# A change to a kernel

A Trainium2 kernel in Tile for eight cores. Each change is traced through the code before it is run; then its result is given, and at the end why.

## The inputs

From the reference program:

~~~python
D_MODEL = 1024
BATCH = 1
SEQ = 256
DEPTH = 2
N_MIXERS = 2
N_GLA = (DEPTH + 1) // 2
N_FOX = DEPTH // 2
N_DENSE = (DEPTH + 1) // 2
N_MOE = DEPTH // 2
GLA_HEADS = 4
GLA_DK = D_MODEL // 2
GLA_DV = D_MODEL
GLA_HK = GLA_DK // GLA_HEADS
GLA_HV = GLA_DV // GLA_HEADS
GLA_GATE_RANK = 16
GLA_GATE_TAU = 16.0
GLA_CHUNK = 64
GLA_IN_DIM = 2 * GLA_DK + 2 * GLA_DV + GLA_GATE_RANK
FOX_HEAD_DIM = 64
FOX_HEADS = D_MODEL // FOX_HEAD_DIM
FOX_Q_BLOCK = 128
FOX_IN_DIM = 4 * D_MODEL + FOX_HEADS
FOX_FORGET_BIAS = 3.0
D_FF = 7 * D_MODEL // 2
N_EXPERTS = 8
TOP_K = 2
EPS = 1e-6
kernel_name = "hybrid_gla_fox_moe_adaln"
_drawn_inputs = setup_float32
def setup_float32(seed: int = 0) -> dict:
    key = jax.random.key(0)
    ks = jax.random.split(key, 24)
    D = D_MODEL
    f32 = jnp.float32
    def nrm(k, shape, fan_in, s=1.0):
        return (s * fan_in ** -0.5) * jax.random.normal(k, shape, f32)
    def rn(k, shape):
        return jax.random.normal(k, shape, f32)
    return {
        "x": rn(ks[0], (BATCH, SEQ, D)),
        "c": rn(ks[1], (BATCH, D)),
        "ada_w": nrm(ks[2], (DEPTH, D, 6 * D), D, 0.5),
        "ada_b": 0.02 * rn(ks[3], (DEPTH, 6 * D)),
        "norm_gain": 1.0 + 0.1 * rn(ks[4], (DEPTH, 2, D)),
        "gla_w_in": nrm(ks[5], (N_GLA, D, GLA_IN_DIM), D),
        "gla_w_gate_up": nrm(ks[6], (N_GLA, GLA_GATE_RANK, GLA_DK), GLA_GATE_RANK),
        "gla_b_gate": 0.1 * rn(ks[7], (N_GLA, GLA_DK)),
        "gla_o_norm": 1.0 + 0.1 * rn(ks[8], (N_GLA, GLA_HV)),
        "gla_w_out": nrm(ks[9], (N_GLA, GLA_DV, D), GLA_DV),
        "fox_w_in": nrm(ks[10], (N_FOX, D, FOX_IN_DIM), D),
        "fox_b_f": FOX_FORGET_BIAS + 0.1 * rn(ks[11], (N_FOX, FOX_HEADS)),
        "fox_q_norm": 1.0 + 0.1 * rn(ks[12], (N_FOX, FOX_HEAD_DIM)),
        "fox_k_norm": 1.0 + 0.1 * rn(ks[13], (N_FOX, FOX_HEAD_DIM)),
        "fox_w_out": nrm(ks[14], (N_FOX, D, D), D),
        "ffn_w_gate": nrm(ks[15], (N_DENSE, D, D_FF), D),
        "ffn_w_up": nrm(ks[16], (N_DENSE, D, D_FF), D),
        "ffn_w_down": nrm(ks[17], (N_DENSE, D_FF, D), D_FF),
        "moe_w_router": nrm(ks[18], (N_MOE, D, N_EXPERTS), D),
        "moe_b_router": 0.01 * rn(ks[19], (N_MOE, N_EXPERTS)),
        "moe_w_gate": nrm(ks[20], (N_MOE, N_EXPERTS, D, D_FF), D),
        "moe_w_up": nrm(ks[21], (N_MOE, N_EXPERTS, D, D_FF), D),
        "moe_w_down": nrm(ks[22], (N_MOE, N_EXPERTS, D_FF, D), D_FF),
    }
def setup_float32(seed=0):
    import zlib
    import numpy as np
    out = dict(_drawn_inputs(seed))
    spreads = {}
    factors = {'gla_b_gate': 5.359,
     'fox_b_f': 8.0,
     'fox_q_norm': 8.0,
     'fox_k_norm': 8.0,
     'moe_b_router': 15.473}
    for name, (base, spread) in spreads.items():
        noise = np.random.default_rng([zlib.crc32(name.encode()), seed]).standard_normal(out[name].shape)
        drawn = base * np.exp(spread * noise) if base else spread * noise
        out[name] = __import__('jax').numpy.asarray(drawn.astype(out[name].dtype))
    for name, factor in factors.items():
        out[name] = (out[name] * factor).astype(out[name].dtype)
    return out
def setup_inputs():
    return {k: jnp.asarray(v).astype(jnp.bfloat16) for k, v in setup_float32(0).items()}
~~~

## The kernel

This version passes the check below. Parts that the changes do not touch are left out, as marked.

~~~python
import concourse.bass as bass
import concourse.tile as tile
from concourse import mybir
from concourse.masks import make_identity
A = mybir.AluOpType
AF = mybir.ActivationFunctionType
AX = mybir.AxisListType.X
BF = mybir.dt.bfloat16
F32 = mybir.dt.float32
I32 = mybir.dt.int32
ET = mybir.EngineType
G = [list(range(8))]
EPS = 1e-6
def input_shard_spec():
    e = ("core_a", "core_b", "hbm")
    return {
        "c": (None, e),
        "ada_w": (None, e, None),
        "gla_w_out": (None, None, e),
        "fox_w_out": (None, None, e),
        "ffn_w_gate": (None, None, e),
        "ffn_w_up": (None, None, e),
# ... lines 23 to 27 left out
def kernel(tc, ins, outs):
    nc = tc.nc
    out = outs[0]
    V, S, P, T = nc.vector, nc.scalar, nc.gpsimd, nc.tensor
# ... lines 32 to 41 left out
    ):
        CH = 14336
# ... lines 44 to 48 left out
        def big():
            return B.tile([128, 8, 272], BF, name="big")
        def mm():
            return MM.tile([128, 512], F32, name="mm")
        def f1k(shape=(128, 256), dt=F32):
            return F.tile(list(shape), dt, name="f1k")
        def h512():
            return H.tile([128, 256], BF, name="h512")
        def sm(shape, dt, name):
            return SM.tile(shape, dt, name=name)
        _e = [0]
        def tmpE(shape, dt, name, bytes_):
            t = W.tile(shape, dt, name=name, offset=oE + _e[0])
            _e[0] += (bytes_ + 31) // 32 * 32
            assert _e[0] <= 2 * CH
            return t
        _d = [0]
        def tmpD(shape, dt, name, bytes_):
            t = W.tile(shape, dt, name=name, offset=oD + _d[0])
            _d[0] += (bytes_ + 31) // 32 * 32
            assert _d[0] <= 4 * CH
            return t
        _a = [0]
        def tmpA(shape, dt, name, bytes_):
            t = AP_.tile(shape, dt, name=name, offset=_a[0])
            _a[0] += (bytes_ + 31) // 32 * 32
            assert _a[0] <= CH
            return t
        def after(inst, on):
            tc.add_manual_dep(inst.ins, on.ins.name,
                              mybir.DependencyInfo(mybir.DependencyClass.Sync, mybir.DependencyReason.DATA),
                              reason="paced load")
# ... lines 81 to 84 left out
        def mmw(n):
            t = mm()
            for _ in range(n):
                T.matmul(t[:], wrm[:].to_broadcast([128, 128]), wrm[:].to_broadcast([128, 512]), start=True, stop=True)
            return t
        def dummy(t, n):
            for _ in range(n):
                T.matmul(t[:], wrm[:].to_broadcast([128, 128]), wrm[:].to_broadcast([128, 512]), start=True, stop=True)
        def new_stream():
            streams[0] += 1
            return f"s{streams[0]}"
        def ld(out_, in_, eng=None):
            i = (eng or nc.sync).dma_start(out=out_, in_=in_)
            if gate[0] is not None:
                after(i, gate[0])
            return i
        def load_set(i):
            return S.add_instruction(mybir.InstLoadActFuncSet(
                name=nc.get_next_instruction_name(), act_func_set_id=i, ins=[], outs=[]))
        def col(ap):
            return ap.rearrange("o (p f) -> (o p) f", f=1)
# ... lines 106 to 143 left out
        def loads_gla():
            ld(wgla[:, :, 144:272], gsrc[:, :, bass.ds(hd * 128 + 512, 128)])
            ld(wgla[:, :, 272:528], gsrc[:, :, bass.ds(hd * 256 + 1024, 256)])
            ld(wgla[:, :, 528:656], gsrc[:, :, bass.ds(sp * 128 + 2048, 128)])
            ld(ong[:], col(ins["gla_o_norm"][0:1, bass.ds((sp % 2) * 128, 128)]))
            loads_ada(0, 3)
            ld(wgo[:], ins["gla_w_out"][0].rearrange("(p k) n -> p k n", p=128))
            ld(bfr[:], ins["fox_b_f"][0:1, bass.ds(sp * 2, 2)].to_broadcast([128, 2]))
            for i, nm in enumerate(("fox_q_norm", "fox_k_norm")):
                for hh in range(2):
                    ld(qkn[hh * 64:hh * 64 + 64, i:i + 1], col(ins[nm][0:1, :]))
        def loads_ada(lo, hi):
            for j in range(lo, hi):
                src = ins["ada_w"][0, :, 2048 + j * 2048:4096 + j * 2048] if j < 2 else ins["ada_w"][1, :, j * 2048 - 4096:j * 2048 - 2048]
                ld(adaB[:, j * 2048:j * 2048 + 2048], src)
        def loads_router():
            ld(wrn[:], ins["moe_w_router"][0].rearrange("(k p) e -> k (p e)", p=128))
            ld(wro[:], ins["moe_w_router"][0][bass.ds(sp * 128, 128), :])
            ld(brb[:], ins["moe_b_router"][0:1, :].to_broadcast([128, 8]))
        def loads_ffn(t, nm, h):
            ld(t[:, h * 4:h * 4 + 4], ins[nm][0].rearrange("(k p) n -> p k n", p=128)[:, h * 4:h * 4 + 4])
        def loads_ffn_d(h):
            ld(ffd[0:112, h * 2:h * 2 + 2], ins["ffn_w_down"][0].rearrange("(k p) n -> p k n", p=112)[:, h * 2:h * 2 + 2])
        def loads_fox():
            fsrc = ins["fox_w_in"][0].rearrange("(k p) n -> p k n", p=128)
            for j in range(4):
                ld(wfx[:, :, 2 + 128 * j:130 + 128 * j], fsrc[:, :, bass.ds(sp * 128 + 1024 * j, 128)])
# ... lines 171 to 174 left out
        def bulk(n):
            for q in range(done[0], min(done[0] + n, 80)):
                if q < 64:
# ... lines 178 to 180 left out
                    if k == 0:
                        lst[c] = W.tile([128, 8, 896], BF, name=f"wgu{w}{c}", offset=offs[c])
                    ld(lst[c][:, k:k + 1], src[c][:, k:k + 1, :])
                else:
                    c, k = divmod(q - 64, 4)
                    if k == 0:
                        wdt[c] = W.tile([128, 28, 256], BF, name=f"wd{c}", offset=o_wd[c])
                    for f0, f1 in ((0, 7),) if q < 79 else ((0, 4), (4, 7)):
                        ld(wdt[c][:, 7 * k + f0:7 * k + f1], dsrc[k][:, f0:f1, c * 256:(c + 1) * 256])
            done[0] = min(done[0] + n, 80)
# ... lines 191 to 204 left out
        P.affine_select(out=maskD[:], in_=maskD[:], pattern=[[1, 128]], compare_op=A.is_ge, fill=0.0, base=0, channel_multiplier=-1)
# ... lines 206 to 217 left out
        P.affine_select(out=mneg[:], in_=mneg[:], pattern=[[-1, 128]], compare_op=A.is_ge, fill=-1e30, base=0, channel_multiplier=1)
# ... lines 219 to 226 left out
        V.tensor_copy(cf[:], cr[:])
        S.activation(ce[:], cf[:], AF.Exp, scale=-1.0)
        V.tensor_scalar(ce[:], ce[:], 1.0, None, op0=A.add)
        V.reciprocal(ce[:], ce[:])
        V.tensor_mul(cond[:], cf[:], ce[:])
        mod = sm([128, 96], F32, "mod")
        def matvec(ps, wt, lo, hi):
            for i in range(lo, hi):
                T.matmul(ps[:, i:i + 1], wt[:, i * 128:(i + 1) * 128], cond[:], start=True, stop=True)
        def mods_send(ps, n, name):
            part = sm([128, n], F32, "part" + name)
            gate[0] = V.tensor_copy(part[:], ps[:, 0:n])
            allp = tmpE([128, 8, n], F32, "allp" + name, n * 32)
            with tc.collective(replica_groups=G, stream=new_stream(), shared_outs=[allp[:]], sems=1) as cc:
                inc = cc.remote_dma_broadcast_einops(allp[:], part[:], remote_sem=cc.sems[0], repeat="R p f -> S p R f")
                cc.wait_inc(cc.sems[0], inc, acquire=[allp[:]])
            return allp
        def mods_recv(allp, base, n):
            V.tensor_reduce(mod[:, base:base + n], allp[:].rearrange("p r f -> p f r"), axis=AX, op=A.add)
            V.tensor_add(mod[:, base:base + n], mod[:, base:base + n], abias[:, base:base + n])
        psA = mmw(9)
# ... lines 248 to 256 left out
        psg = TR.tile([128, 1024], BF, name="tr")
# ... lines 258 to 270 left out
        abias = gb[:, 32:128]
        S.activation(rs0[:], ssq0[:], AF.Ln, scale=1.0 / 1024, bias=epsb[:])
        S.activation(rs0[:], rs0[:], AF.Exp, scale=-0.5)
        dg = tmpA([128, 2, 128], BF, "dg", 512)
        for n in range(2):
# ... lines 276 to 283 left out
        def mkA(idx, layer, which):
            sc = mod[:, layer * 48 + which * 24 + 8: layer * 48 + which * 24 + 16]
            V.scalar_tensor_tensor(Aall[:, idx, :], sc, 1.0, gains[:, idx * 8:idx * 8 + 8], op0=A.add, op1=A.mult)
        mkA(0, 0, 0)
        hT = big()
        for dt_ in range(8):
            i_ = pxs[dt_ // 2][:, (dt_ % 2) * 256:(dt_ % 2) * 256 + 256]
            if dt_ % 2 == 0:
                V.tensor_scalar(hT[:, dt_, 0:256], i_, Aall[:, 0, dt_:dt_ + 1], mod[:, dt_:dt_ + 1], op0=A.mult, op1=A.add)
            else:
                S.activation(hT[:, dt_, 0:256], i_, AF.Identity, scale=Aall[:, 0, dt_:dt_ + 1], bias=mod[:, dt_:dt_ + 1])
        def proj(ps, wt, c0, x, n=256, m=128):
            for k in range(8):
                T.matmul(ps, wt[:, k, c0:c0 + m], x[:, k, 0:n], start=(k == 0), stop=(k == 7))
        def gt(name, dt=F32, w=256):
            return tmpA([128, w], dt, name, w * (4 if dt == F32 else 2))
        _a[0] = 0
        psl, psz, psq, psk = mm(), mm(), mm(), mm()
# ... lines 302 to 305 left out
        xtp = TR.tile([128, 1024], BF, name="tr")
# ... lines 307 to 317 left out
        S.activation(za[:], psz[:, 0:256], AF.Abs, bias=bgf[:])
        V.tensor_scalar(z[:], psz[:, 0:256], bgf[:], 0.0, op0=A.add, op1=A.min)
        S.activation(za[:], za[:], AF.Exp, scale=-1.0)
        S.activation(za[:], za[:], AF.Ln, bias=1.0)
        V.tensor_sub(z[:], z[:], za[:])
        bs = gt("bs")
        V.tensor_tensor_scan(bs[:], rst[:], z[:], 0.0, op0=A.mult, op1=A.add)
        eb, enb = gt("eb"), gt("enb")
        S.activation(eb[:], bs[:], AF.Exp, scale=1.0 / 16)
        S.activation(enb[:], bs[:], AF.Exp, scale=-1.0 / 16)
        vt = gt("vt", BF, 512)
        pvs = [mm(), mm()]
# ... lines 330 to 332 left out
        for n in range(2):
            S.copy(vt[:, n * 256:(n + 1) * 256], pvs[n][:, 0:256])
        qd, ki, ke, kE, q2 = gt("qd", BF), gt("ki", BF), gt("ke", BF), gt("kE", BF, 128), gt("q2", BF, 128)
        c4 = lambda t: t[:].rearrange("p (c t) -> p c t", c=4)
# ... lines 337 to 356 left out
        ktp = TR.tile([128, 1024], BF, name="tr")
        T.transpose(ktp[:, 0:128], kE[:], ident[:])
        kEt = gt("kEt", BF, 128)
        S.copy(kEt[:], ktp[:, 0:128])
        sr = gt("sr")
        S.activation(sr[:], psr[:, 0:256], AF.Exp, scale=-1.0)
        S.activation(sr[:], sr[:], AF.Ln, bias=1.0)
        V.tensor_copy(q2[:, 0:64], qd[:, 128:192])
# ... lines 365 to 369 left out
        U = gt("U", BF)
# ... lines 371 to 379 left out
        on = gt("on", BF)
        otp = TR.tile([128, 1024], BF, name="tr")
        for n in range(2):
            S.activation(junk[:, n * 256:n * 256 + 256], pos_[n][:, 0:256], AF.Square, accum_out=oss[:, n:n + 1])
        S.activation(ors[:], oss[:], AF.Ln, scale=1.0 / 256, bias=epsb[:])
        S.activation(ors[:], ors[:], AF.Exp, scale=-0.5)
        S.activation(sr[:], sr[:], AF.Exp, scale=-1.0)
        for n in range(2):
            sl = slice(n * 128, (n + 1) * 128)
# ... lines 389 to 394 left out
        def ag_send(g):
            ga = big()
            with tc.collective(replica_groups=G, stream=new_stream(), shared_outs=[ga[:, :, 0:256]], sems=1) as cc:
                inc = cc.remote_dma_broadcast_einops(ga[:, :, 0:256], g[:], remote_sem=cc.sems[0], repeat="R (q k) f -> S (R q) k f", sizes={"k": 8})
                cc.wait_inc(cc.sems[0], inc, acquire=[ga[:, :, 0:256]])
            return ga
# ... lines 401 to 405 left out
        def mods_own(lo, hi, a0, a1):
            o3 = mod[:].rearrange("p (j t) -> p j t", t=8)[:, lo:hi, bass.ds(pv, 1)]
            V.tensor_copy(own[:, lo:hi].unsqueeze(2), o3)
            for a in range(a0, a1):
                mkA(a, a // 2, a % 2)
            V.tensor_copy(Aown[:, a0:a1].unsqueeze(2), Aall[:, a0:a1, bass.ds(pv, 1)])
            V.tensor_copy(modb[:, lo * 8:hi * 8], mod[:, lo * 8:hi * 8])
        mods_recv(allpB, 16, 48)
        mods_own(0, 8, 1, 3)
        def residual(ps, gcol, xold):
            xn = f1k()
            V.scalar_tensor_tensor(xn[:], ps[:, 0:256], own[:, gcol:gcol + 1], xold[:], op0=A.mult, op1=A.add)
            return xn
        def spread_send(xn, aidx, bcol):
# ... lines 420 to 436 left out
        def rms_bcast(rg):
            p2 = mm()
            T.matmul(p2[:, 0:256], ones8[:], rg[:], start=True, stop=True)
            rb = f1k()
            S.activation(rb[:], p2[:, 0:256], AF.Ln, scale=1.0 / 1024, bias=epsb[:])
            S.activation(rb[:], rb[:], AF.Exp, scale=-0.5)
            return rb
        ps = mmw(12)
# ... lines 445 to 467 left out
        for m in range(4):
            pu, tu = mm(), tus[m % 2]
            proj(pu[0:112, 0:257], ffu, m * 112, xg, 257, 112)
            V.tensor_mul(tu[0:112], pu[0:112, 0:256], rb[0:112])
            V.scalar_tensor_tensor(actf[0:112, m, :], tu[0:112], pu[0:112, 256:257], tgs[m][0:112], op0=A.add, op1=A.mult)
        fsrc_ = big()
        pds = {}
        def down(s, ks):
            if s not in pds:
                pds[s] = mm() if s < 6 else [mm(), mm()]
            for k, j in [(k, j) for k in ks for j in range(2)] if s < 6 else [(k, j) for j in range(2) for k in ks]:
                if True:
                    T.matmul(pds[s][j][:, 0:256] if s == 6 else pds[s][:, j * 256:(j + 1) * 256], ffd[0:112, k, (s + j) * 128:(s + j + 1) * 128], actf[0:112, k, :],
                             start=(k == 0 and (j == 0 or s == 6)), stop=(k == 3 and (j == 1 or s == 6)))
            if s == 6:
                S.copy(fsrc_[:, 6, 0:256], pds[6][0][:, 0:256])
                gate[0] = V.tensor_copy(fsrc_[:, 7, 0:256], pds[6][1][:, 0:256])
            elif ks[-1] == 3:
                ev = V.tensor_copy if s % 4 == 0 else S.copy
                gate[0] = ev(fsrc_[:, s:s + 2, 0:256], pds[s][:].rearrange("p (a b) -> p a b", a=2))
        down(0, (0, 1, 2))
# ... lines 489 to 493 left out
        def a2a_send(src):
            dst = big()
            with tc.collective(replica_groups=G, stream=new_stream(), shared_outs=[dst[:, :, 0:256]], sems=1) as cc:
                inc = cc.remote_dma_broadcast_einops(dst[:, :, 0:256], src[:, :, 0:256], remote_sem=cc.sems[0], rearrange="R p S f -> S p R f")
                cc.wait_inc(cc.sems[0], inc, acquire=[dst[:, :, 0:256]])
            return dst
        def a2a_sum(dst, w):
            ps = mmw(w)
            for r in range(8):
                T.matmul(ps[:, 0:256], ident[:], dst[:, r, 0:256], start=(r == 0), stop=(r == 7))
            return ps
# ... lines 505 to 529 left out
        wtp = TR.tile([128, 1024], BF, name="tr")
# ... lines 531 to 547 left out
            T.matmul(pfb[:, 0:2], modb[:, 48 + k:49 + k].to_broadcast([128, 128]), wfx[:, k, 0:2], start=(k == 0), stop=(k == 7))
        fbb = sm([128, 2], F32, "fbb")
        V.tensor_add(fbb[:], pfb[:, 0:2], bfr[:])
        pb = mm()
        for k in range(8):
            T.matmul(pb[:, 0:8], modb[:, 72 + k:73 + k].to_broadcast([128, 128]), wr[:, :, k], start=(k == 0), stop=(k == 7))
        rconst = sm([128, 8], F32, "rconst")
        V.tensor_add(rconst[:], pb[:, 0:8], brb[:])
        pf = mm()
        for n in range(2):
            T.matmul(pf[:, 4 + n:5 + n], rg[:, n * 128:(n + 1) * 128], ones8[:, 0:1], start=True, stop=True)
        for n in range(2):
            for k in range(8):
                T.matmul(pf[:, n * 2:n * 2 + 2], xg[:, k, n * 128:(n + 1) * 128], wfx[:, k, 0:2], start=(k == 0), stop=(k == 7))
        rt = sm([128, 2], F32, "rtf")
        S.activation(rt[:], pf[:, 4:6], AF.Ln, scale=1.0 / 1024, bias=epsb[:])
        S.activation(rt[:], rt[:], AF.Exp, scale=-0.5)
        fu, fa = sm([128, 2, 2], F32, "fu"), sm([128, 2, 2], F32, "fa")
        fhi, flo = sm([128, 2, 2], BF, "fhi"), sm([128, 2, 2], BF, "flo")
        for n in range(2):
            V.scalar_tensor_tensor(fu[:, n, :], pf[:, n * 2:n * 2 + 2], rt[:, n:n + 1], fbb[:], op0=A.mult, op1=A.add)
        V.scalar_tensor_tensor(fa[:], fu[:], -1.0, fu[:], op0=A.mult, op1=A.max)
        pvv, pgg = mm(), mm()
        proj(pvv[:, 0:257], wfx, 258, xg, 257)
        pms = mm()
        for i in (0, 1):
            T.matmul(pms[:, i * 256:i * 256 + 256], blk[:], sqs[i][:], start=True, stop=True)
        S.activation(fa[:], fa[:], AF.Exp, scale=-1.0)
        S.activation(fa[:], fa[:], AF.Ln, bias=1.0)
        for i in (0, 1):
            V.tensor_scalar(tq[i][:], tq[i][:], bX[:, i:i + 1], qkf[:, i:i + 1], op0=A.add, op1=A.mult)
        V.scalar_tensor_tensor(fu[:], fu[:], 0.0, fa[:], op0=A.min, op1=A.subtract)
        V.tensor_scalar(fhi[:], fu[:], -1.0, None, op0=A.mult)
        V.scalar_tensor_tensor(flo[:], fu[:], -1.0, fhi[:], op0=A.mult, op1=A.subtract)
        proj(pgg[:, 0:257], wfx, 386, xg, 257)
        for i in (0, 1):
            S.activation(rq[i][:], pms[:, i * 256:i * 256 + 256], AF.Ln, scale=(1.0, 1.0 / 64)[i], bias=(epsq, epsb)[i][:])
            S.activation(rq[i][:], rq[i][:], AF.Exp, scale=-0.5)
        V.tensor_copy(bX[:, 2:3], pvv[:, 256:257])
        V.tensor_mul(tv[:], pvv[:, 0:256], rb[:])
        V.tensor_mul(qn[:], tq[0][:], rq[0][:])
        V.tensor_mul(knz[0:64, 0, :], tq[1][0:64], rq[1][0:64])
        V.tensor_mul(knz[64:128, 1, :], tq[1][64:128], rq[1][64:128])
        vT = h512()
        S.activation(vT[:], tv[:], AF.Identity, bias=bX[:, 2:3])
        V.tensor_scalar(nb[:], pgg[:, 256:257], -1.0, None, op0=A.mult)
        V.tensor_mul(sg[:], pgg[:, 0:256], rb[:])
        pl = [mm(), mm()]
        for qt in range(2):
            N = 128 * (qt + 1)
            for h in range(2):
                o = h * N
                for w, t in enumerate((fhi, flo)):
                    T.matmul(pl[qt][:, o:o + N], t[:, 0, h:h + 1].to_broadcast([128, 128]), triF[:, 0:N], start=(w == 0 and h == 0), stop=False)
                    if qt:
                        T.matmul(pl[qt][:, o + 128:o + 256], t[:, 1, h:h + 1].to_broadcast([128, 128]), triF[:, 0:128], start=False, stop=False)
                T.matmul(pl[qt][:, o + N - 128:o + N], ident[:], mneg[:], start=False, stop=False)
        vtp = TR.tile([128, 1024], BF, name="tr")
        for n in range(2):
            T.transpose(vtp[:, n * 128:(n + 1) * 128], vT[:, n * 128:(n + 1) * 128], ident[:])
        for qt in range(2):
            N = 128 * (qt + 1)
            for h in range(2):
                o = h * N
                T.matmul(pl[qt][:, o:o + N], qn[:, qt * 128:(qt + 1) * 128], knz[:, h, 0:N], start=False, stop=(h == 1))
        nmx, den = sm([128, 2, 2], F32, "nmx"), sm([128, 2, 2], F32, "den")
        for qt in range(2):
            N = 128 * (qt + 1)
            V.tensor_reduce(nmx[:, qt, :], pl[qt][:, 0:2 * N].rearrange("p (h k) -> p h k", h=2), axis=AX, op=A.max, negate=True)
            for h in range(2):
                S.activation(pes[qt][:, h, :], pl[qt][:, h * N:h * N + N], AF.Exp, bias=nmx[:, qt, h:h + 1], accum_out=den[:, qt, h:h + 1])
        S.activation(sg[:], sg[:], AF.Exp, scale=-1.0, bias=nb[:])
        S.activation(sg[:], sg[:], AF.Ln, bias=1.0)
        V.tensor_copy(vv[:], vtp[:, 0:256])
        ptps = [TR.tile([128, 1024], BF, name="tr") for _ in range(2)]
        for qt in range(2):
            V.reciprocal(den[:, qt, :], den[:, qt, :])
            for h in range(2):
                V.tensor_scalar(pes[qt][:, h, :], pes[qt][:, h, :], den[:, qt, h:h + 1], None, op0=A.mult)
                if h == 0:
                    mmw(2)
                for kt in range(qt + 1):
                    o = (qt + kt) * 128
                    T.transpose(ptps[h][:, o:o + 128], pes[qt][:, h, kt * 128:(kt + 1) * 128], ident[:])
        gTx = h512()
        pos_ = [mmw(1), mm()]
        S.activation(sg[:], sg[:], AF.Exp, scale=-1.0)
        for h in range(2):
            ev = V.tensor_copy if h == 0 else S.copy
            ev(pt[:, h].rearrange("p b c -> p (b c)"), ptps[h][:, 0:384])
        for h in range(2):
            po = pos_[h]
            T.matmul(po[:, 0:128], vv[:, 0:128], pt[:, h, 0, :], start=True, stop=True)
            T.matmul(po[:, 128:256], vv[:, 0:128], pt[:, h, 1, :], start=True, stop=False)
            T.matmul(po[:, 128:256], vv[:, 128:256], pt[:, h, 2, :], start=False, stop=True)
            hs = slice(h * 64, h * 64 + 64)
            gate[0] = V.tensor_mul(gTx[hs], po[hs, 0:256], sg[hs])
        gag = ag_send(gTx)
        bulk(6)
        mz = [mm() for _ in range(4)]
        mg = mm()
        for t in mz + [mg]:
            V.memset(t[:], 0.0)
        ps = mmw(10)
        proj(ps[:, 0:256], wfo, 0, gag)
        x3 = residual(ps, 8, x2)
        xa = h512()
        V.tensor_scalar(xa[:], x3[:], Aown[:, 3:4], None, op0=A.mult)
        sq = h512()
        S.activation(sq[:], x3[:], AF.Square)
        pr = mmw(1)
        for n in range(2):
            T.matmul(pr[:, n * 8:n * 8 + 8], x3[:, n * 128:(n + 1) * 128], wrA[:], start=True, stop=True)
        for n in range(2):
            T.matmul(pr[:, 16 + n:17 + n], sq[:, n * 128:(n + 1) * 128], ones[:, 0:1], start=True, stop=True)
        xtp = TR.tile([128, 1024], BF, name="tr")
        for n in range(2):
            T.transpose(xtp[:, n * 128:(n + 1) * 128], xa[:, n * 128:(n + 1) * 128], ident[:])
        rpart = sm([128, 18], F32, "rpart")
        V.tensor_copy(rpart[:], pr[:, 0:18])
        xat = h512()
        gate[0] = S.copy(xat[:], xtp[:, 0:256])
        rall = sm([128, 8, 18], F32, "rall")
        xall = big()
        with tc.collective(replica_groups=G, stream=new_stream(), shared_outs=[rall[:], xall[:, :, 0:256]], sems=2) as cc:
            i1 = cc.remote_dma_broadcast_einops(rall[:], rpart[:], remote_sem=cc.sems[0], repeat="R p f -> S p R f")
            i2 = cc.remote_dma_broadcast_einops(xall[:, :, 0:256], xat[:], remote_sem=cc.sems[1], repeat="R p f -> S p R f")
            cc.wait_inc(cc.sems[0], i1, acquire=[rall[:]])
            cc.wait_inc(cc.sems[1], i2, acquire=[xall[:, :, 0:256]])
        bulk(80)
        px = mm()
        for n in range(2):
            T.matmul(px[:, n * 128:n * 128 + 128], x3[:, n * 128:(n + 1) * 128], identF[:], start=True, stop=True)
        x3t = f1k()
        S.copy(x3t[:], px[:, 0:256])
        rsum = sm([128, 18], F32, "rsum")
        V.tensor_reduce(rsum[:], rall[:].rearrange("p r f -> p f r"), axis=AX, op=A.add)
        rt = sm([128, 2], F32, "rt")
        S.activation(rt[:], rsum[:, 16:18], AF.Ln, scale=1.0 / 1024, bias=epsb[:])
        S.activation(rt[:], rt[:], AF.Exp, scale=-0.5)
        load_set(18)
        lg = sm([128, 2, 8], F32, "lg")
        mx = sm([128, 2, 8], F32, "mx")
        for n in range(2):
            V.scalar_tensor_tensor(lg[:, n, :], rsum[:, n * 8:n * 8 + 8], rt[:, n:n + 1], rconst[:], op0=A.mult, op1=A.add)
        for n in range(2):
            V.max(mx[:, n, :], lg[:, n, :])
        grp = pv // 4 * 4
        lo = lg[:, :, bass.ds(grp, 4)]
        m1, m2 = mx[:, :, 0:1], mx[:, :, 1:2]
        b4 = lambda t: t.to_broadcast([128, 2, 4])
        ew, w1 = sm([128, 2, 1], F32, "ew"), sm([128, 2, 1], F32, "w1")
        s1, mk, mr, cmb = (sm([128, 2, 4], F32, n) for n in ("s1", "mk", "mr", "cmb"))
        mkb = sm([128, 2, 4], BF, "mkb")
        V.tensor_tensor(mkb[:], lo, b4(m2), op=A.is_ge)
        pc = mmw(7)
        T.matmul(pc[:, 8:12], ones[:], mkb[:, 0, :], start=True, stop=False)
        T.matmul(pc[:, 8:12], ones[:], mkb[:, 1, :], start=False, stop=True)
        T.matmul(pc[:, 0:4], triF[:, 0:128], mkb[:, 0, :], start=True, stop=True)
        T.matmul(pc[:, 4:8], triF[:, 0:128], mkb[:, 1, :], start=True, stop=False)
        T.matmul(pc[:, 4:8], ones[:], mkb[:, 0, :], start=False, stop=True)
        V.tensor_sub(ew[:], m1, m2)
        S.activation(w1[:], ew[:], AF.Tanh, scale=0.5)
        V.tensor_tensor(mk[:], lo, b4(m2), op=A.is_ge)
        V.tensor_tensor(mr[:], mk[:], b4(rt[:].unsqueeze(2)), op=A.mult)
        cnt = sm([1, 6], I32, "cnt")
        V.tensor_scalar(cnt[:, 0:4], pc[0:1, 8:12], 32.0, None, op0=A.max)
        pos = sm([128, 2, 4], F32, "pos")
        V.tensor_copy(pos[:].rearrange("p n e -> p (n e)"), pc[:, 0:8])
        def onehot(t, w, e, eng=P):
            for n in range(2):
                eng.tensor_scalar(t[:, n, :], iot[:], pos[:, n, e:e + 1], w[:, n, e:e + 1], op0=A.is_equal, op1=A.mult)
        hgs = [big(), big()]
        hgs += [hgs[0], None]
        regs = [T.shape_register(i) for i in range(6)]
        def gather_mm(e, pgx, o, d):
            for n in range(2):
                T.matmul(pgx[:, o:o + 256].shape_from_register(regs[e]), xall[:, d, n * 128:(n + 1) * 128],
                         Pgs[e][:, n, :].shape_from_register(regs[e]), start=(n == 0), stop=(n == 1))
        def gather_ev(e, pgx, o, d, act_):
            o_, i_, b_ = hgs[e][:, d, 0:256], pgx[:, o:o + 256], mod[:, 72 + d:73 + d]
            if act_:
                S.activation(o_.shape_from_register(rS[e]), i_.shape_from_register(rS[e]), AF.Identity, bias=b_)
            else:
                V.tensor_scalar(o_.shape_from_register(rV[e]), i_.shape_from_register(rV[e]), b_, None, op0=A.add)
        def gather(e, p):
            for d in range(2):
                gather_mm(e, mgs[p % 2], d * 256, 2 * p + d)
            for d in range(2):
                gather_ev(e, mgs[p % 2], d * 256, 2 * p + d, (p % 2) or (p == 2 and d))
        def regld(i):
            T.move_shape([regs[i]], [[(1, T.value_load(cnt[0:1, i:i + 1], min_val=1, max_val=256))]])
        Pgs = [f1k((128, 2, 256), BF)] + [AP_.tile([128, 2, 256], BF, name=f"Pg{e}", offset=10752 + 1024 * e) for e in range(3)]
        onehot(Pgs[0], mr, 0, V)
        for e in range(1, 4):
            onehot(Pgs[e], mr, e)
        mgs = [mg, mm()]
        dummy(mz[0], 2)
        regld(0)
        dummy(mgs[1], 1)
        rV, rS = [V.shape_register(e) for e in range(4)], [S.shape_register(e) for e in range(4)]
        def vsld(e):
            V.move_shape([rV[e]], [[(1, V.value_load(cnt[0:1, e:e + 1], min_val=1, max_val=256))]])
            S.move_shape([rS[e]], [[(1, S.value_load(cnt[0:1, e:e + 1], min_val=1, max_val=256))]])
        vsld(0)
        trs = [TR.tile([128, 1024], BF, name="tr") for _ in range(2)]
        gb6 = mz + mgs + mz[0:2]
        for d in range(8):
            gather_mm(0, gb6[d], d // 6 * 256, d)
            gather_ev(0, gb6[d], d // 6 * 256, d, d % 2)
        c2 = sm([1, 2], F32, "c2")
        V.tensor_reduce(c2[:, 0:1], cnt[0:1, 0:4], axis=AX, op=A.max)
        V.tensor_scalar(c2[:, 1:2], c2[:, 0:1], 128.0, None, op0=A.is_gt)
        V.tensor_scalar(cnt[:, 4:5], c2[:, 1:2], 127.0, 1.0, op0=A.mult, op1=A.add)
        V.tensor_tensor(s1[:], lo, b4(m1), op=A.is_ge)
        vsld(1)
        P.tensor_scalar(ew[:], w1[:], -0.5, 0.5, op0=A.mult, op1=A.add)
        P.tensor_tensor(cmb[:], s1[:], b4(w1[:]), op=A.mult)
        P.tensor_tensor(mk[:], mk[:], b4(ew[:]), op=A.mult)
        P.tensor_add(cmb[:], cmb[:], mk[:])
        sel = sm([128, 48], BF, "sel")
        self_ = sm([128, 16], F32, "selF")
        P.memset(sel[:], 0.0)
        V.tensor_reduce(self_[:], ident[:].rearrange("p (r j) -> p j r", j=16), axis=AX, op=A.add)
        P.tensor_copy(sel[:, 16:32], self_[:])
        acts = []
        for e in range(4):
            acts.append(AP_.tile([128, 7, 256], BF, name=f"act{e}", offset=3584 * e))
            if e == 1:
                pw = W.tile([128, 8, 256], BF, name="pw", offset=o_wg[0])
                hgs[3] = W.tile([128, 8, 256], BF, name="hg3", offset=o_wu[0] + 8192)
                Pcs = [W.tile([128, 2, 256], BF, name=f"Pc{i}", offset=o_wg[0] + 4096 + 1024 * i) for i in range(4)]
                for i in range(4):
                    onehot(Pcs[i], cmb, i)
            for j in range(7):
                f = 7 * e + j
                pe_ = mz[(f + 2) % 4]
                for wl, o0 in ((wgt, 0), (wut, 256)):
                    for k in range(8):
                        T.matmul(pe_[:, o0:o0 + 256].shape_from_register(regs[e]), wl[e][:, k, j * 128:(j + 1) * 128],
                                 hgs[e][:, k, 0:256].shape_from_register(regs[e]), start=(k == 0), stop=(k == 7))
                s_ = f1k()
                S.activation(s_[:], pe_[:, 0:256], AF.Silu)
                V.tensor_mul(acts[e][:, j, :], pe_[:, 256:512], s_[:])
                if f in (4, 8):
                    vsld(f // 4 + 1)
                if f in (0, 4, 5):
                    regld((0, 4, 5).index(f) + 1)
                g = f - 1 if f < 5 else f - 3
                if f in (1, 2, 3, 4, 7, 8, 9, 10, 11, 12, 13, 14):
                    gather(1 + g // 4, g % 4)
                q = {(2, 2): 0, (2, 4): 1, (3, 1): 2, (3, 3): 3}.get((e, j))
                if q is not None:
                    tp = trs[q % 2]
                    for st in range(2):
                        for n in range(2):
                            T.transpose(tp[:, st * 256 + n * 128:st * 256 + (n + 1) * 128], Pcs[q][:, n, st * 128:(st + 1) * 128], ident[:])
                    V.tensor_copy(pw[:, q::4, :], tp[:, 0:512].rearrange("p (a b) -> p a b", a=2))
        GC = ((0, 512), (512, 256), (768, 256))
        def grp_tiles(nm, o):
            return [W.tile([128, 2, n], BF, name=f"{nm}{lo}", offset=o + 4 * lo) for lo, n in GC]
        def gview(ts, c):
            g = max(c - 1, 0)
            return ts[g], c * 256 - GC[g][0]
        srcs = grp_tiles("src", o_wg[0] + 8192)
        yTs = [W.tile([128, 2, 256], BF, name=f"yT{i}", offset=o_wu[0] + i * 1024) for i in range(4)]
        yys = [W.tile([128, 2, 256], BF, name=f"yy{i}", offset=o_wu[0] + 4096 + i * 1024) for i in range(4)]
        def pys_(q):
            b = ((mz[2], mz[3]), (mz[0], mz[1]))[q % 2] if q != 14 else (mz[2], mgs[0])
            return [t[:, 0:256] for t in b]
        def down(q):
            c, e = divmod(q, 4)
            pys = pys_(q)
            for f0, f1 in ((0, 7),) if q < 15 else ((0, 4), (4, 7)):
                for d in range(2):
                    for f in range(f0, f1):
                        T.matmul(pys[d].shape_from_register(regs[e]), wdt[c][:, 7 * e + f, d * 128:d * 128 + 128],
                                 acts[e][:, f, :].shape_from_register(regs[e]), start=(f == 0), stop=(f == 6))
            for d in range(2):
                col_ = mod[:, 88 + 2 * c + d:89 + 2 * c + d]
                if d == 0:
                    V.tensor_scalar(yTs[q % 4][:, d, :], pys[d], col_, None, op0=A.mult)
                else:
                    S.activation(yTs[q % 4][:, d, :], pys[d], AF.Copy, scale=col_)
        def comb_t(q):
            yT, tp = yTs[q % 4], trs[q % 2]
            for d in range(2):
                T.transpose(tp[:, d * 128:d * 128 + 128], yT[:, d, 0:128], ident[:])
            for d in range(2):
                T.matmul(tp[:, 256 + d * 128:384 + d * 128].shape_from_register(regs[4]), yT[:, d, 128:256],
                         ident[:].shape_from_register(regs[4]), start=True, stop=True, is_transpose=True)
            (S.copy if q in (0, 2, 4, 6, 8, 14) else V.tensor_copy)(yys[q % 4][:].rearrange("p a b -> p (a b)"), tp[:, 0:512])
        def acc(c, n):
            if c == 3:
                return (mgs[1], mz[3])[n][:, 0:256]
            return mgs[c % 2][:, n * 256:(n + 1) * 256]
        def comb_s(q):
            c, e = divmod(q, 4)
            yv = yys[q % 4]
            for n in range(2):
                T.matmul(acc(c, n), pw[:, e, n * 128:(n + 1) * 128], yv[:, 0, :], start=(e == 0 and (n == 0 or c == 3)), stop=False)
            for n in range(2):
                for h in range(2):
                    T.matmul(acc(c, n)[:, h * 128:(h + 1) * 128].shape_from_register(regs[4]), pw[:, 4 + e, n * 128:(n + 1) * 128],
                             yv[:, 1, h * 128:(h + 1) * 128].shape_from_register(regs[4]), start=False, stop=(e == 3 and h == 1 and (n == 1 or c == 3)))
            if e == 3:
                for n in range(2):
                    t, lo_ = gview(srcs, c)
                    (V.tensor_copy if n == 0 else S.copy)(t[:, n, lo_:lo_ + 256], acc(c, n))
        for q in range(13):
            if q == 2:
                regld(4)
            if q > 1:
                comb_t(q - 2)
            down(q)
            if q > 2:
                comb_s(q - 3)
        comb_t(11)
        comb_s(10)
        comb_t(12)
        comb_s(11)
        dsts = grp_tiles("dst", o_wg[1])
        x3q = W.tile([32, 8, 128], F32, name="x3q", offset=o_wg[1] + 4096)
        xot = W.tile([32, 1024], BF, name="xot", offset=o_wg[1] + 8192)
        fins = grp_tiles("fin", o_wu[1])
        def token_sum(c, ps):
            t, lo_ = gview(dsts, c)
            for n in range(2):
                T.matmul(ps[0:32, 0:256], sel[:, 16 - 16 * n:48 - 16 * n], t[:, n, lo_:lo_ + 256], start=(n == 0), stop=(n == 1))
            V.tensor_add(xot[:, c * 256:(c + 1) * 256], ps[0:32, 0:256], x3q[:, 2 * c:2 * c + 2, :].rearrange("q a b -> q (a b)"))
        with tc.collective(replica_groups=G, stream=new_stream(), shared_outs=[t[:] for t in dsts + fins + [x3q]], sems=7) as cc:
            def a2a(i):
                return cc.remote_dma_broadcast_einops(dsts[i][:], srcs[i][:], remote_sem=cc.sems[i], rearrange="R (S q) n f -> S (R q) n f")
            def ag(i):
                return cc.remote_dma_broadcast_einops(fins[i][:], xot[:, GC[i][0]:GC[i][0] + GC[i][1]], remote_sem=cc.sems[3 + i], repeat="R (n q) f -> S (R q) n f", sizes={"n": 2})
            incs = [a2a(0), a2a(1)]
            incx = cc.remote_dma_broadcast_einops(x3q[:], x3t[:].rearrange("p (n f) -> p n f", n=2), remote_sem=cc.sems[6], rearrange="R (S q) n f -> S (n q) R f")
            cc.wait_inc(cc.sems[0], incs[0], acquire=[dsts[0][:]])
            cc.wait_inc(cc.sems[1], incs[1], acquire=[dsts[1][:]])
            cc.wait_inc(cc.sems[6], incx, acquire=[x3q[:]])
            down(13)
            comb_s(12)
            down(14)
            comb_t(13)
            down(15)
            comb_t(14)
            comb_s(13)
            comb_t(15)
            token_sum(0, mz[2])
            comb_s(14)
            comb_s(15)
            token_sum(1, mgs[0])
            token_sum(2, mz[0])
            incs.append(a2a(2))
            incf = [ag(0), ag(1)]
            cc.wait_inc(cc.sems[2], incs[2], acquire=[dsts[2][:]])
            token_sum(3, mz[1])
            incf.append(ag(2))
            for i in range(3):
                cc.wait_inc(cc.sems[3 + i], incf[i], acquire=[fins[i][:]])
        ov = out[0].rearrange("(n p) d -> p n d", n=2)
        for i, (lo_, n) in enumerate(GC):
            (nc.sync, nc.scalar, nc.sync)[i].dma_start(out=ov[:, :, lo_:lo_ + n], in_=fins[i][:])
~~~

## The check

Each version is built for the chip and then run in the instruction-level simulator with its race detector on. The run must end, and the outputs must be finite and agree with the reference within bounds. A version can fail by a data race, a semaphore race, a deadlock, NaN or inf, wrong values, a read of memory that it has not written, or a refusal by the build. The simulator fills memory that was never written with NaN and refuses most reads of bytes that still belong to an earlier tile. Tile gives a tile its slot at its first write; tiles of one tag take their slots in the order in which the code first writes them, while other ready work may be reordered; a deadlock over slots is found when the kernel is built. The race detector takes semaphore waits and drains, with what follows from them, as order. Queue order serves between TensorE's matmuls and transposes, except in the row-tile case below; on another engine it does not order a compute instruction's write after an earlier compute instruction's read, whatever the distance. It also counts as data races, when nothing orders them, two engines on one PSUM bank and 32-partition quadrant, reads included; two matmuls from different row tiles of one tiling mode into one bank and quadrant; and two Pool instructions in which different Q7 cores both read or both write the same 16 partitions, the cores being counted from each operand's start partition. A wait on an engine's compute instruction covers its earlier compute instructions. Most reads of SBUF or PSUM bytes last written under another tensor's name are refused, padding included.

## Change 1, to the kernel above

~~~diff
--- before.py
+++ after.py
@@ -745,7 +745,7 @@
         dummy(mz[0], 2)
         regld(0)
         dummy(mgs[1], 1)
-        rV, rS = [V.shape_register(e) for e in range(4)], [S.shape_register(e) for e in range(4)]
+        rV, rS = [V.shape_register(e) for e in range(6)], [S.shape_register(e) for e in range(6)]
         def vsld(e):
             V.move_shape([rV[e]], [[(1, V.value_load(cnt[0:1, e:e + 1], min_val=1, max_val=256))]])
             S.move_shape([rS[e]], [[(1, S.value_load(cnt[0:1, e:e + 1], min_val=1, max_val=256))]])
@@ -759,6 +759,7 @@
         V.tensor_reduce(c2[:, 0:1], cnt[0:1, 0:4], axis=AX, op=A.max)
         V.tensor_scalar(c2[:, 1:2], c2[:, 0:1], 128.0, None, op0=A.is_gt)
         V.tensor_scalar(cnt[:, 4:5], c2[:, 1:2], 127.0, 1.0, op0=A.mult, op1=A.add)
+        V.tensor_scalar(cnt[:, 5:6], c2[:, 1:2], 255.0, 1.0, op0=A.mult, op1=A.add)
         V.tensor_tensor(s1[:], lo, b4(m1), op=A.is_ge)
         vsld(1)
         P.tensor_scalar(ew[:], w1[:], -0.5, 0.5, op0=A.mult, op1=A.add)
@@ -789,8 +790,8 @@
                 s_ = f1k()
                 S.activation(s_[:], pe_[:, 0:256], AF.Silu)
                 V.tensor_mul(acts[e][:, j, :], pe_[:, 256:512], s_[:])
-                if f in (4, 8):
-                    vsld(f // 4 + 1)
+                if f in (4, 8, 16):
+                    vsld({4: 2, 8: 3, 16: 5}[f])
                 if f in (0, 4, 5):
                     regld((0, 4, 5).index(f) + 1)
                 g = f - 1 if f < 5 else f - 3
@@ -812,6 +813,8 @@
         srcs = grp_tiles("src", o_wg[0] + 8192)
         yTs = [W.tile([128, 2, 256], BF, name=f"yT{i}", offset=o_wu[0] + i * 1024) for i in range(4)]
         yys = [W.tile([128, 2, 256], BF, name=f"yy{i}", offset=o_wu[0] + 4096 + i * 1024) for i in range(4)]
+        for t in yTs + yys:
+            P.memset(t[:], 0.0)
         def pys_(q):
             b = ((mz[2], mz[3]), (mz[0], mz[1]))[q % 2] if q != 14 else (mz[2], mgs[0])
             return [t[:, 0:256] for t in b]
@@ -826,9 +829,9 @@
             for d in range(2):
                 col_ = mod[:, 88 + 2 * c + d:89 + 2 * c + d]
                 if d == 0:
-                    V.tensor_scalar(yTs[q % 4][:, d, :], pys[d], col_, None, op0=A.mult)
+                    V.tensor_scalar(yTs[q % 4][:, d, :].shape_from_register(rV[e]), pys[d].shape_from_register(rV[e]), col_, None, op0=A.mult)
                 else:
-                    S.activation(yTs[q % 4][:, d, :], pys[d], AF.Copy, scale=col_)
+                    S.activation(yTs[q % 4][:, d, :].shape_from_register(rS[e]), pys[d].shape_from_register(rS[e]), AF.Copy, scale=col_)
         def comb_t(q):
             yT, tp = yTs[q % 4], trs[q % 2]
             for d in range(2):
@@ -836,7 +839,12 @@
             for d in range(2):
                 T.matmul(tp[:, 256 + d * 128:384 + d * 128].shape_from_register(regs[4]), yT[:, d, 128:256],
                          ident[:].shape_from_register(regs[4]), start=True, stop=True, is_transpose=True)
-            (S.copy if q in (0, 2, 4, 6, 8, 14) else V.tensor_copy)(yys[q % 4][:].rearrange("p a b -> p (a b)"), tp[:, 0:512])
+            yy, act_ = yys[q % 4], q in (0, 2, 4, 6, 8, 13)
+            (S.copy if act_ else V.tensor_copy)(yy[:, 0, :], tp[:, 0:256])
+            if act_:
+                S.activation(yy[:, 1, :].shape_from_register(rS[5]), tp[:, 256:512].shape_from_register(rS[5]), AF.Copy)
+            else:
+                V.tensor_copy(yy[:, 1, :].shape_from_register(rV[5]), tp[:, 256:512].shape_from_register(rV[5]))
         def acc(c, n):
             if c == 3:
                 return (mgs[1], mz[3])[n][:, 0:256]
@@ -893,9 +901,9 @@
             comb_t(14)
             comb_s(13)
             comb_t(15)
-            token_sum(0, mz[2])
             comb_s(14)
             comb_s(15)
+            token_sum(0, mz[2])
             token_sum(1, mgs[0])
             token_sum(2, mz[0])
             incs.append(a2a(2))
~~~

### Trace

1. Hunks in order.
 - `rV, rS`: six shape registers per engine instead of four.
 - `cnt[:, 5:6]` written from `c2[:, 1:2]`: 255·flag+1, an int32 column of the [1, 6] tile.
 - `vsld` calls at f = 4, 8, 16 with arguments 2, 3, 5.
 - Pool memsets of four `yTs` and four `yys`, each [128, 2, 256] BF, 1024 bytes per partition, at `o_wu[0]` + 0..8191.
 - `down`: evacuation of `pys` into `yTs` sized by `rV[e]` / `rS[e]`.
 - `comb_t`: one 512-column copy becomes a fixed 256-column copy plus one sized by register 5; the ScalarE set has 13 in place of 14.
 - `token_sum(0, mz[2])` moves below `comb_s(14)` and `comb_s(15)`.

2. Registers. TensorE already has `T.shape_register(i) for i in range(6)`, so indices 0 to 5 are formed on an engine here. Loads per engine: `vsld(0)`, `vsld(1)`, then f=4 gives 2, f=8 gives 3 (the old `f // 4 + 1` gave 2 and 3), and f=16 gives 5. f=16 is e=2, j=2, so it is reached in the 28 trips. Index 4 is neither loaded nor used on V or S. Every used index is loaded before `down(0)`.

3. Is `cnt` column 5 written before `value_load(cnt[0:1, 5:6])`? `V.tensor_scalar(cnt[:, 5:6], c2[:, 1:2], 255.0, 1.0, ...)` stands ahead of the e loop, and the load is at f=16. Values are 1 or 256, inside `min_val=1, max_val=256`. The column lies inside `sm([1, 6], I32, "cnt")`. The read by each engine is a traced dependency, for which Tile emits the wait, V's own read included. The earlier max reduction reads `cnt[0:1, 0:4]` only. Closed.

4. Memset placement. `yTs` take `o_wu[0]` + 0..4095, `yys` 4096..8191, `hg3` begins at 8192. Eight times 1024 is 8192, so there is no overlap with `hg3`. The bytes below belonged to `wut[0]`, last read by TensorE in expert 0's up projection. Does the memset come too early? It is the first write of each tile, so the slot is given there, and it waits for the release of the older tile, whose readers are the e=0 matmuls. Those need `hgs[0]`, the expert's weights and `acts`-side work, plus onehots issued earlier on Pool; nothing in expert 0 waits on these memsets, so no cycle forms. All memsets start at partition 0 and cover 128, so each Q7 core keeps its own 16 partitions against the onehots and against the other memsets. The operands are in SBUF, legal for Pool.

5. `down` by hand. q=0: c=0, e=0, `pys` = (mz[2], mz[3]). Matmuls write the first cnt[0] columns through `regs[0]`; V now reads and writes the first cnt[0] columns through `rV[0]`. Both registers come from the same `cnt[0:1, 0:1]`, at least 32 and at most 256, so only columns just written are read. Input and output have one register, so element counts agree. Source and destination are both [128, 256] with unit step, the same form as `gather_ev`. q=6: c=1, e=2, `yTs[2]`; q=15: e=3, `yTs[3]`.

6. Do columns from cnt[e] on hold something wrong? The buffer index is q % 4, and `c, e = divmod(q, 4)` makes e = q % 4 as well. Hence `yTs[k]` always serves expert k with the same count, and its tail stays zero from the memset through all four c. A mix of counts in one buffer, which would leave old data, cannot occur. Columns at slots beyond the count meet zero rows of `pw`, since no token has such a position. Finite zeros times zeros add nothing.

7. `comb_t`, flag 0. `regs[4]` is 1, loaded by `regld(4)` at q=2 before `comb_t(0)`. Transposes fill tp columns 0..255 whole; the two others write columns 256 and 384 (with one column each; the Trainium skill says an odd transpose count pairs its last slot with zero, which is column 257 or 385). Register 5 is 1, so `yy[:, 1, 0]` gets column 256. `comb_s` then reads `yv[:, 1, 0]` and, for h=1, `yv[:, 1, 128]`. The latter is no longer copied: is it unwritten? The memset covered all of `yys`, under its own name, and no later write touches column 128 with register 5 at 1. It is zero and finite. Its weights `pw[:, 4 + e]` are slots from 128 up, all zero when the largest count is at most 128. Closed by `for t in yTs + yys`.

8. `comb_t`, flag 1. `regs[4]` is 128, so tp columns 256..511 are all written; register 5 is 256 and copies all of them. `comb_s` reads both 128-column halves. The result equals the former 512-column copy. The two values 128 and 256 come from the same flag, so they cannot disagree.

9. Order between engines on these tiles. Pool's memset precedes V's or S's write of the same bytes as a write after write in the trace; TensorE's read follows V or S. Even where the tracker takes the register-sized write as covering the whole slice, TensorE waits on V or S, which waited on Pool: the path is transitive. V and S split `yT` by d, disjoint bytes. On reuse at q+4 the writer is ordered behind the transposes that read the buffer. For `yys`, q=13 (`yys[1]`) is S and q=14 (`yys[2]`) is V; each tp evacuation uses one engine for both parts. `trs[q % 2]` is rewritten at q+2 after both reads, which Tile orders within the tensor.

10. Operand rules. V and S read bf16 PSUM at column 256, element-aligned, and write bf16 to SBUF; PSUM is not written in bf16 by them. `AF.Copy` with no scale or bias pointer is a plain copy; the skill lists copy as filler in every activation set, so no foreign table is needed beside Silu.

11. `token_sum(0, mz[2])` later. `mz[2]` is last used by `down(14)`, evacuated by V into `yTs[2]`, before and after the move. `comb_s(14)` and `comb_s(15)` accumulate in `acc(3, n)`, that is `mgs[1]` and `mz[3]`, other banks. `token_sum(1, mgs[0])` follows `down(14)`'s use of `mgs[0]` as before. The wait on `cc.sems[0]` still precedes, and `a2a(2)` still follows `comb_s(15)`, whose e == 3 branch fills `srcs[2]`. All peers sent `a2a(0)` before any `wait_inc` of this collective, so the move adds no cross-core cycle; increments are unchanged.

12. Space: no new tile is created and registers grow by two per engine; the builder's register limit is not printed and TensorE's six build. The riskiest new access is `comb_s` reading `yv[:, 1, 128]` with flag 0, closed by the Pool memset; next is the stale tail of `yTs`, closed by e = q % 4. No fault was found, so the forecast is that the version passes.

Verdict before the run: it passes the check (chance of passing: 87 in 100).

### Result

The version passed the check.

## Why change 1 passed

A near version read memory that it had not written, or went out of bounds:

~~~text
concourse.bass_interp.WorkerFailure: Worker process crashed during simulation: 1 (exit code 1), 2 (exit code 1), 3 (exit code 1), 4 (exit code 1), 5 (exit code 1), 6 (exit code 1), 7 (exit code 1), 8 (exit code 1)
Worker 1 raised RuntimeError: Attempt to read data for sbuf tensor yy0_2148 (id: 227) accessed memory that's potentially conflicting with
- wgu10_798 (line 182, id: 104)
(The other workers' errors are in this exception's `raised`, and on stderr.)
~~~

From that version to this one:

~~~diff
--- before.py
+++ after.py
@@ -814,4 +814,6 @@
         yTs = [W.tile([128, 2, 256], BF, name=f"yT{i}", offset=o_wu[0] + i * 1024) for i in range(4)]
         yys = [W.tile([128, 2, 256], BF, name=f"yy{i}", offset=o_wu[0] + 4096 + i * 1024) for i in range(4)]
+        for t in yTs + yys:
+            P.memset(t[:], 0.0)
         def pys_(q):
             b = ((mz[2], mz[3]), (mz[0], mz[1]))[q % 2] if q != 14 else (mz[2], mgs[0])
~~~

The place where it could most easily have broken is `comb_s`. With the flag at 0, `rS[5]` and `rV[5]` hold 1, so `comb_t` writes only column 0 of `yy[:, 1, :]`. `comb_s` still reads `yv[:, 1, h * 128:(h + 1) * 128]` through `regs[4]`, also 1, so h = 1 takes column 128, which no copy wrote.

`for t in yTs + yys: P.memset(t[:], 0.0)` keeps it right: every byte is written under the tile's own name before the first read. The near version differs by exactly these two lines. Its message names a read of `yy0_2148` that conflicts with `wgu10_798`; `yys` lie at `o_wu[0] + 4096`, over the old expert weight tile, so bytes not rewritten still count as that tile's. The message names no column. With the flag at 1 the two copies fill all of `yy0`, so a refused read of it means that the flag was 0 on that core, and column 128 is then the only one that `comb_s` reads and no copy wrote. The rule, that most reads of bytes last written under another tensor's name are refused, comes from the check and the message.

The memset also zeroes `yTs`: `comb_t` reads all 128 columns of `yT[:, d, 0:128]`, while `down` now writes only the count. The values stay right because `e = q % 4` keeps one count per buffer, and the columns left at zero belong to slots no token holds.

On a chip. No chip run of this version is shown, and a pass in the simulator leaves that open.

The trace in hindsight. The forecast was right, and step 7 decided it: column 128 is "no longer copied" and the memset covers it, which is what the near version's message bears out. Step 6 argues the same for the tails of `yTs`, which the message does not name. Step 12's register limit and step 4's view of slot release were unseen builder matters; the pass settles both for this build.

To carry over. When an evacuation into a tile laid over old bytes is cut to a register-held size, check that every column that a later matmul such as `comb_s`'s takes, second halves included, is first written under that tile's name, and that those of them which the evacuation leaves out are finite and meet zero weights.
